# A change to a kernel

A Trainium2 kernel in raw Bass. Each change is traced through the code before it is run; then its result is given, and at the end why.

## The inputs

From the reference program:

~~~python
D_MODEL = 1024
BATCH = 1
SEQ = 256
DEPTH = 2
N_MIXERS = 3
GRID_W = 64
Q_BLOCK = 128
EPS = 1e-6
D_FF = 2816
FFN_RES = 0.5
DIFF_HEAD_DIM = 64
DIFF_HEADS = D_MODEL // (2 * DIFF_HEAD_DIM)
ROPE_THETA = 500000.0
ROPE_DIMS = DIFF_HEAD_DIM // 4
NA_HEAD_DIM = 64
NA_HEADS = D_MODEL // NA_HEAD_DIM
NA_WIN_H = 8
NA_WIN_W = 16
GQA_HEAD_DIM = 64
GQA_Q_HEADS = D_MODEL // GQA_HEAD_DIM
GQA_KV_HEADS = GQA_Q_HEADS // 4
AXIAL_THETA = 10000.0
N_A = len(range(0, DEPTH, N_MIXERS))
N_B = len(range(1, DEPTH, N_MIXERS))
N_C = len(range(2, DEPTH, N_MIXERS))
DEPTH_2 = 1
HEAD_DIM = 64
N_MOBA_HEADS = 8
N_FOX_HEADS = 8
MOBA_WIDTH = N_MOBA_HEADS * HEAD_DIM
FOX_WIDTH = N_FOX_HEADS * HEAD_DIM
MOBA_BLOCK = 256
MOBA_TOPK = 3
Q_CHUNK = 128
ROPE_DIM = HEAD_DIM // 4
D_FF_2 = 11 * D_MODEL // 4
CONV_WIDTH = 3
NORM_EPS = 1e-6
N_BRANCH = 2
NEG_INF = -1e30
IN_SPLITS = (MOBA_WIDTH, MOBA_WIDTH, MOBA_WIDTH, FOX_WIDTH, FOX_WIDTH, FOX_WIDTH, N_FOX_HEADS, N_BRANCH * D_MODEL)
def setup_inputs(seed=0):
    out = dict(first_inputs(seed))
    for name, value in second_inputs(seed + 1).items():
        if name != "x":
            out[name + "_2"] = value
    return out
def setup_inputs(seed=0):
    import zlib
    import numpy as np
    out = dict(_drawn_inputs(seed))
    spreads = {}
    factors = {'attn_norm_g_2': 8.0,
     'b_forget_2': 8.0,
     'b_gate_2': 5.538,
     'moba_q_norm_g_2': 8.0,
     'moba_k_norm_g_2': 8.0,
     'fox_q_norm_g_2': 8.0,
     'fox_k_norm_g_2': 8.0,
     'ffn_norm_g_2': 6.829,
     'ffn_conv_b_2': 8.0}
    for name, (base, spread) in spreads.items():
        noise = np.random.default_rng([zlib.crc32(name.encode()), seed]).standard_normal(out[name].shape)
        drawn = base * np.exp(spread * noise) if base else spread * noise
        out[name] = __import__('jax').numpy.asarray(drawn.astype(out[name].dtype))
    for name, factor in factors.items():
        out[name] = (out[name] * factor).astype(out[name].dtype)
    return out
~~~

## The kernel

This version passes the check below. Parts that the changes do not touch are left out, as marked.

~~~python
from contextlib import ExitStack
import concourse.bass as bass
from concourse import mybir
F32 = mybir.dt.float32
F32R = mybir.dt.float32r
ALU = mybir.AluOpType
ACT = mybir.ActivationFunctionType
AX_X = mybir.AxisListType.X
P = 128
S = 256
NT = S // P
D = 1024
# ... lines 13 to 18 left out
DMA2 = 32
# ... lines 20 to 37 left out
def build(nc, x, norm_g, ffn1_wg, ffn1_wu, ffn1_wd, ffn2_wg, ffn2_wu, ffn2_wd, diff_w_in, diff_w_out,
# ... lines 39 to 43 left out
    with ctx:
# ... lines 45 to 48 left out
        raw = sb("raw", [P, RING, 2, 512])
        whi = sb("whi", [P, RING, 2, 512], F32R)
# ... lines 51 to 126 left out
        ps = ctx.enter_context(nc.psum_tensor("ps", [P, 8, 512], F32))
        Y, Z = 0, 4
        scratch = nc.dram_tensor("rpb_scratch", (64, 508), F32, kind="Internal").ap()
        s_dma = [sem(f"unit_landed{i}") for i in range(RING)]
        s_hi = sem("hi_done")
# ... lines 132 to 226 left out
        def load(sp, n0, it, dsts_srcs):
            s = slot(n0)
            sp.wait_ge(s_lo, n0 + 1 + RING * it)
            for dst, src in dsts_srcs(raw[:, s]):
                sp.dma_start(dst, src).then_inc(s_dma[s], 16)
        def hi(act, n0, it=0):
            if isinstance(it, int) and n0 + RING * it >= N_UNITS:
                return
            s = slot(n0)
            act.wait_ge(s_dma[s], DMA2 * (n0 // RING + 1) + DMA2 * it)
            act.wait_ge(s_used, n0 + 1 + RING * it)
            nc.scalar.copy(whi[:, s], raw[:, s]).then_inc(s_hi, 1)
        def lo(dve, n0, it=0):
            if isinstance(it, int) and n0 + RING * it >= N_UNITS:
                return
            s = slot(n0)
            dve.wait_ge(s_hi, n0 + 1 + RING * it)
            nc.vector.tensor_tensor(wlo[:, s], raw[:, s], whi[:, s].bitcast(F32), ALU.subtract).then_inc(s_lo, 1)
        def mm3(outs, ahi, alo, s, i, start, stop):
            last = None
            for t in range(NT):
                c = slice(t * P, (t + 1) * P)
                nc.tensor.matmul(outs[t], ahi[:, c], whi[:, s, i], start=start, stop=False)
                nc.tensor.matmul(outs[t], ahi[:, c], wlo[:, s, i], start=False, stop=False)
                last = nc.tensor.matmul(outs[t], alo[:, c], whi[:, s, i], start=False, stop=stop)
            return last
        def rounded_first(pe, r, ins, s):
            pe.wait_ge(s_xh, XB[r] + 1)
            for i, (k, outs, start) in enumerate(ins):
                for t in range(NT):
                    c = slice(t * P, (t + 1) * P)
                    nc.tensor.matmul(outs[t], xhi[:, k, c], whi[:, s, i], start=start, stop=False)
                    nc.tensor.matmul(outs[t], xhi[:, k, c], wlo[:, s, i], start=False, stop=False)
            pe.wait_ge(s_xl, XB[r] + 1)
            for i, (k, outs, start) in enumerate(ins):
                for t in range(NT):
                    last = nc.tensor.matmul(outs[t], xlo[:, k, t * P:(t + 1) * P], whi[:, s, i], start=False, stop=False)
            last.then_inc(s_used, 1)
        def rounded_part(pe, n0, r, j, t):
            s, c, o = slot(n0 + j), slice(t * P, (t + 1) * P), ps[:, Y + t]
            pe.wait_ge(s_hi, n0 + j + 1)
            pe.wait_ge(s_xh, XB[r] + 4 * t + j + 1)
            for i in range(2):
                nc.tensor.matmul(o, xhi[:, 2 * j + i, c], whi[:, s, i], start=j == 0 and i == 0, stop=False)
# ... lines 271 to 273 left out
        def rest_part(pe, n0, r, j, t):
            s, c, o = slot(n0 + j), slice(t * P, (t + 1) * P), ps[:, Y + t]
            pe.wait_ge(s_xl, XB[r] + 4 * t + j + 1)
            for i in range(2):
                last = nc.tensor.matmul(o, xlo[:, 2 * j + i, c], whi[:, s, i], start=False, stop=j == UP - 1 and i == 1)
# ... lines 279 to 305 left out
        def first_of_all(pe, n0, mid):
            def rounded(j, t, part):
                s, c, o = slot(n0 + j), slice(t * P, (t + 1) * P), ps[:, Y + t]
                if part is whi:
                    pe.wait_ge(s_hi, n0 + j + 1)
# ... lines 311 to 313 left out
                for i in range(2):
                    nc.tensor.matmul(o, xhi[:, 2 * j + i, c], part[:, s, i], start=part is whi and j == 0 and i == 0, stop=False)
            rounded(0, 0, whi)
            rounded(0, 0, wlo)
            rest_part(pe, n0, 0, 0, 0)
            rounded(1, 0, whi)
# ... lines 320 to 322 left out
            rounded(0, 1, whi)
            rounded(1, 1, whi)
# ... lines 325 to 327 left out
            rounded(2, 0, whi)
# ... lines 329 to 332 left out
            rounded(2, 1, whi)
            rounded(2, 0, wlo)
            rounded(2, 1, wlo)
            rounded(3, 0, whi)
            rounded(3, 1, whi)
# ... lines 338 to 342 left out
        def held_rows(pe, units, base, r):
            for t in range(NT):
                c = slice(t * P, (t + 1) * P)
                for u, (n0, ahi, alo, ready) in enumerate(units):
# ... lines 347 to 353 left out
                    for i in range(2):
                        o = ps[:, base + 2 * t + i]
                        nc.tensor.matmul(o, ahi[:, c], whi[:, s, i], start=False, stop=False)
                        nc.tensor.matmul(o, ahi[:, c], wlo[:, s, i], start=False, stop=False)
                        last = nc.tensor.matmul(o, alo[:, c], whi[:, s, i], start=False, stop=end)
# ... lines 359 to 375 left out
        def last_rows(pe, n0, acts, base, ready=None):
            for u in range(2):
                pe.wait_ge(s_lo, RING + n0 + u + 1)
            for idx, u in ((0, 0), (1, 0), (0, 1), (1, 1), (2, 0), (2, 1), (3, 0), (3, 1)):
# ... lines 380 to 385 left out
                nc.tensor.matmul(o, ahi[:, c], whi[:, w, i], start=False, stop=False)
                nc.tensor.matmul(o, ahi[:, c], wlo[:, w, i], start=False, stop=False)
                last = nc.tensor.matmul(o, alo[:, c], whi[:, w, i], start=False, stop=u == 1)
# ... lines 389 to 397 left out
        def keep_warm(pe, count, out_):
            for _ in range(count):
                nc.tensor.matmul(out_, ident, ident, start=True, stop=True)
# ... lines 401 to 494 left out
        def next_dve(dve, r, gain, last):
# ... lines 496 to 498 left out
            for j in range(2):
                lo(dve, last - 1 + j + RING)
        def post_dve(dve, steps, q, last, r, gain):
            dve.wait_ge(s_gp, 16 * (q + 1))
            for t in range(NT):
# ... lines 504 to 511 left out
                if t == 0:
                    lo(dve, last - 2 + RING)
# ... lines 514 to 542 left out
        def gate_up(pe, n0, it, units=range(UP)):
            for j in units:
                col_unit(pe, n0 + j, it, j, [Z, Z + 1])
        def ffn_pe_with(pe, f, n0, r, turn, early=False, nr=None, mid=None):
# ... lines 547 to 576 left out
            keep_warm(pe, 6, ps[:, Z, 0:P])
# ... lines 578 to 634 left out
        def ffn_dve(dve, f, n0):
# ... lines 636 to 657 left out
            lo(dve, n0 + RING)
            gated(0, Y)
            for j in range(1, UP):
                lo(dve, n0 + RING + j)
            hidden(0, 0)
            hidden(0, 1)
            def body(it):
                for j in range(3):
                    lo(dve, n0 + RING + 4 + j, it)
                gated(it + 1)
                lo(dve, n0 + RING + 7, it)
                if not isinstance(it, int):
                    dve.wait_ge(s_hc, 2 * b + 2 * (it + 1) + 2)
                    turn_blocks(it + 1, range(2))
                    lo(dve, n0 + RING + 8, it)
                    turn_blocks(it + 1, range(2, 4))
                    lo(dve, n0 + RING + 9, it)
# ... lines 675 to 679 left out
                lo(dve, n0 + RING + 8, it)
# ... lines 681 to 710 left out
        def tops_dve(dve, n0, units=range(UP)):
            for j in units:
                lo(dve, n0 + RING + j)
# ... lines 714 to 734 left out
        def part_quarter(pe, n0, r, u, at):
# ... lines 736 to 739 left out
            nc.tensor.matmul(o, xhi[:, k, c], whi[:, s, i], start=k == 0, stop=False)
            nc.tensor.matmul(o, xhi[:, k, c], wlo[:, s, i], start=False, stop=False)
            last = nc.tensor.matmul(o, xlo[:, k, c], whi[:, s, i], start=False, stop=False)
# ... lines 743 to 1215 left out
        def conv_ffn_dve(dve, steps):
# ... lines 1217 to 1240 left out
            for j in range(4):
                lo(dve, n0 + RING + j)
# ... lines 1243 to 1245 left out
            def body(it):
                for j in range(3):
                    lo(dve, n0 + RING + 4 + j, it)
# ... lines 1249 to 1255 left out
                lo(dve, n0 + RING + 7, it)
                if not isinstance(it, int):
                    lo(dve, n0 + RING + 8, it)
                conv(it + 1)
                if not isinstance(it, int):
                    lo(dve, n0 + RING + 9, it)
# ... lines 1262 to 1264 left out
                for j in range(2):
                    hidden(it + 1, j)
                    lo(dve, n0 + RING + 8 + j, it)
# ... lines 1268 to 1318 left out
        def _(pool):
            steps = Steps(pool, s_p)
            pool.dma_start(rowsB[B_ATTN:B_ATTN + 8], attn_norm_g_2.rearrange("a (k c) -> (a k) c", c=P)).then_inc(s_rowsB, 16)
            pool.dma_start(rowsB[B_FFN:B_FFN + 8], ffn_norm_g_2.rearrange("a (k c) -> (a k) c", c=P)).then_inc(s_rowsB, 16)
            pool.dma_start(rowsB[B_SUB:B_SUB + 1], diff_subln).then_inc(s_rowsB, 16)
            pool.dma_start(rowsB[B_CONV:B_CONV + 66], ffn_conv_w_2.rearrange("a j (k c) -> (a j k) c", c=P)).then_inc(s_rowsB, 16)
            pool.dma_start(rowsB[B_CONV + 66:B_CONV + 88], ffn_conv_b_2.rearrange("a (k c) -> (a k) c", c=P)).then_inc(s_rowsB, 16)
            nc.gpsimd.memset(nh[:], -0.5).then_inc(s_nh, 1)
            pool.wait_ge(s_nh, 1)
            pre_pool(pool, steps, 0)
            pool.dma_start(cst[:, P:], const_pack[:, P:C_END]).then_inc(s_cst2, 16)
            nc.gpsimd.memset(pad, MASKED).then_inc(s_pad, 1)
            pool.wait_ge(s_pad, 1)
            for r in range(GR):
                src = bass.AP(na_rpb.tensor, (7 - r) * 31, [[15 * 31, NAH], [31, GR], [1, 31]])
                pool.dma_start(pad[r::GR, :, 48:79], src).then_inc(s_rp, 16)
            pool.wait_ge(s_rp, 16 * GR)
            nc.gpsimd.tensor_copy(padx.rearrange("p (x j) -> p j x", j=4), pad).then_inc(s_ilv, 1)
            pool.wait_ge(s_ilv, 1)
            pool.dma_start(scratch, padx).then_inc(s_scr, 16)
            pool.dma_start(win, const_pack[:, C_WIN:C_ALL].rearrange("p (w k) -> p w k", w=4)).then_inc(s_win, 16)
            pool.wait_ge(s_scr, 16)
            for i in range(64):
                w, cc = i // 16, i % 16
                if i % 8 == 0:
                    pool.wait_ge(s_ht, i // 8 + 1)
                src = bass.AP(scratch.tensor, 4 * (NW[w] // 4 - 16 * w - cc + GW - 1), [[508, 8], [8 * 508, 8], [1, P]])
                pool.dma_start(nab[cc::16, :, w], src).then_inc(s_nab, 16)
            pool.dma_start(lamv[:].rearrange("p a c -> p (a c)"), diff_lambda.rearrange("a b c -> a (b c)").broadcast_to([P, 4 * HD])).then_inc(s_lam, 16)
            for i, g in enumerate((moba_q_norm_g_2, moba_k_norm_g_2, fox_q_norm_g_2, fox_k_norm_g_2)):
                pool.dma_start(qkg[:, i], g.broadcast_to([P, HD])).then_inc(s_b2, 16)
            pool.dma_start(bfg[:], b_forget_2.broadcast_to([P, 8])).then_inc(s_b2, 16)
            pool.dma_start(wf[:], w_in_2[0, :, 3072:3080].rearrange("(k p) c -> p k c", p=P)).then_inc(s_wf, 16)
            post_pool(pool, steps, 0, 0.5)
            pre_pool(pool, steps, 1)
            zero_pool(pool, 0, 1)
            for g in range(4):
                pool.wait_ge(s_ss, g + 1)
                c = slice(4 * (g // 2), 4 * (g // 2) + 4)
                rstd(steps, ro[:, g % 2, c], sso[:, g % 2, c], P).then_inc(s_ro, 1)
            post_pool(pool, steps, 1, 1.0)
            pre_pool(pool, steps, 2)
            pool.wait_ge(s_nab, 16 * 64)
            pool.wait_ge(s_win, 16)
            for i in range(NAP):
                pool.wait_ge(s_used, used(n["f1"] + 3 * i))
                v = nab[:, i // 2, 2 * (i % 2):2 * (i % 2) + 2]
                nc.gpsimd.tensor_tensor(v, v, win[:, 2 * (i % 2):2 * (i % 2) + 2], ALU.add).then_inc(s_nar, 1)
            post_pool(pool, steps, 2, 0.5)
            pre_pool(pool, steps, 3)
            post_pool(pool, steps, 3, 0.5)
            pre_pool(pool, steps, 4)
            pool.wait_ge(s_rx, 5)
            nc.gpsimd.memset(qB[0:HD, :, :, HD:P], 0.0).then_inc(s_kz, 1)
            nc.gpsimd.memset(qB[HD:P, :, :, 0:HD], 0.0).then_inc(s_kz, 1)
            q_move_pool(pool)
            for half in range(2):
                na_values(pool, half, 1)
            post_pool(pool, steps, 4, 1.0)
            pre_pool(pool, steps, 5)
            post_pool(pool, steps, 5, 0.5)
            pool.dma_start(bgate, b_gate_2.rearrange("a b c -> a (b c)").broadcast_to([P, 2 * D])).then_inc(s_aux2, 16)
            pre_pool(pool, steps, 6)
            zero_pool(pool, 2, 6)
            nc.gpsimd.memset(lf4, 0.0).then_inc(s_one, 1)
            pool.wait_ge(s_one, 1)
            nc.gpsimd.memset(cL[HD:P].bitcast(F32), 1.0).then_inc(s_one, 1)
            pool.wait_ge(s_one, 2)
            nc.gpsimd.memset(cB[0:HD], 1.0).then_inc(s_one, 1)
            pool.wait_ge(s_one, 3)
            for t in range(NT):
                pool.wait_ge(s_ss, 4 + 2 * (t + 1))
                rstd(steps, ro[:, t], sso[:, t], HD).then_inc(s_ro, 1)
            pre_pool(pool, steps, 7)
            conv_ffn_pool(pool)
        @block.scalar
        def _(act):
            rows = norm_g.rearrange("i j (k c) -> (i j k) c", c=P)
            act.dma_start(rowsA[0:KT], rows[0:KT]).then_inc(s_rows, 16)
            act.dma_start(rowsA[KT:], rows[KT:]).then_inc(s_rowsA, 16)
# ... lines 1399 to 1405 stand in the diff
            split_act(act, 0, gainA(0, 0), 1, 0)
            hi(act, 2)
            split_act(act, 0, gainA(0, 0), 1, 1)
            hi(act, 3)
            act.wait_ge(s_gT, 2)
            nc.scalar.copy(gA[:, KT:], ps[:, Y + 2, KT:96])
            nc.scalar.copy(gB[:], ps[:, Y + 2, P:P + B_END]).then_inc(s_gev, 1)
            for s in s_x:
                act.wait_ge(s, 16)
            hi(act, 4)
            for t in range(NT):
                pre_act(act, 0, t)
            hi(act, 5)
            ffn_act(act, 0, n["f0"], 0)
            post_act(act, 0, 1, n["f0"] + 65, 0.5, 1, gainA(0, 2), 1)
            def na_qkv_act(n0, r):
                for e in range(4):
                    tops_act(act, n0 + UP * e)
                    evac_act(act, 1, n0, e, r, IN_ORDER)
                tops_act(act, n0 + UP * 4, range(2))
                na_k_act(act)
                tops_act(act, n0 + UP * 4, range(2, UP))
                evac_act(act, 1, n0, 4, r, IN_ORDER)
                hi(act, n0 + UP * 5 + RING)
                def between(i):
                    if i == 8:
                        evac_act(act, 1, n0, 5, r, IN_ORDER)
                    if i in (2, 4, 7):
                        hi(act, n0 + UP * 5 + RING + (2, 4, 7).index(i) + 1)
                    if i in (14, 18):
                        hi(act, n["out1"] + RING + i // 18)
                return between
            def qkv_act(m, n0, r):
                for e in range(5):
                    tops_act(act, n0 + UP * e)
                    evac_act(act, m, n0, e, r, IN_ORDER)
                if m == 0:
                    act.wait_ge(s_scr, 16)
                qT_act(act, m)
                kT_act(act, m)
                tops_act(act, n0 + UP * 5, range(1))
                def between(i):
                    if i == 10:
                        evac_act(act, m, n0, 5, r, IN_ORDER)
                    if i in (2, 6, 10):
                        hi(act, n0 + UP * 5 + RING + 1 + i // 4)
                    if i == 16:
                        act.wait_ge(s_sub, 1)
                        out_act(act, 2, 0, Y, 2, gain_sub)
                return between
            act.wait_ge(s_lsum, 1)
            nc.scalar.activation(lam[:, 2:4], lam[:, 0:2], ACT.Exp).then_inc(s_lexp, 1)
            attn_act(act, 0, "diff", qkv_act(0, n["qkv0"], 1))
            for j in range(2):
                hi(act, n["out0"] + RING + j)
            out_act(act, 2, 1, Z, 1, gain_sub)
            for j in range(2, 5):
                hi(act, n["out0"] + RING + j)
            post_act(act, 1, 2, n["out0"] + 7, 1.0, 3, gainA(0, 4), 2)
            ffn_act(act, 1, n["f1"], 2)
            post_act(act, 2, 3, n["f1"] + 65, 0.5, 4, gainA(1, 0), 3)
            ffn_act(act, 2, n["f2"], 3)
            post_act(act, 3, 4, n["f2"] + 65, 0.5, 5, gainA(1, 2), 4)
            na_act(act, n["qkv1"], na_qkv_act(n["qkv1"], 4))
            for j in range(2, 5):
                hi(act, n["out1"] + RING + j)
            post_act(act, 4, 5, n["out1"] + 7, 1.0, 7, gainA(1, 4), 5)
            ffn_act(act, 3, n["f3"], 5)
            post_act(act, 5, 6, n["f3"] + 65, 0.5, 8, gainB(B_ATTN), 6)
            n0, ng = n["qkv2"], n["gates"]
            act.wait_ge(s_wf, 16)
            nc.scalar.copy(wfx[:, :, 0:8], wf[:]).then_inc(s_wfh, 1)
            for e in range(4):
                tops_act(act, n0 + UP * e)
                evac_act(act, 2, n0, e, 6, B2_ORDER)
            act.wait_ge(s_qa, 16)
            act.wait_ge(s_qv, 16)
            for k in range(4):
                if k == 3:
                    act.wait_ge(s_ss, 5)
                nc.scalar.activation(sq4[k], qkv[:, k // 2, (k % 2) * 1536:(k % 2) * 1536 + D],
                                     ACT.Square).then_inc(s_sq, 1)
            tops_act(act, n0 + UP * 4)
            evac_act(act, 2, n0, 4, 6, B2_ORDER)
            tops_act(act, n0 + UP * 5)
            evac_act(act, 2, n0, 5, 6, B2_ORDER)
            act.wait_ge(s_fv, 2)
            nc.scalar.activation(lf[:, 1], lf[:, 1], ACT.Exp, scale=-1.0).then_inc(s_fe, 1)
            act.wait_ge(s_fe, 1)
            nc.scalar.activation(lf[:, 1], lf[:, 1], ACT.Ln, bias=1.0).then_inc(s_fe, 1)
            tops_act(act, ng)
            act.wait_ge(s_fc, 1)
            nc.scalar.copy(cH, ps[:, Y, 0:S]).then_inc(s_fh, 1)
            tops_act(act, ng + UP)
            qT_act(act, 2)
            tops_act(act, ng + 2 * UP, range(2))
            kT_act(act, 2)
            tops_act(act, ng + 2 * UP, range(2, UP))
            tops_act(act, ng + 3 * UP, range(1))
            nb, no = n["bra"] + RING, n["out2"] + RING
            def between_act(i):
                if i in (2, 3, 5):
                    hi(act, ng + 3 * UP + RING + (i + 1) // 2)
                if i == 14:
                    out_act(act, 9, 0, Y, 2)
                if i == 17:
                    hi(act, nb)
            def sigmoid(g):
                nc.scalar.activation(gates[:, :, g * D:(g + 1) * D], gates[:, :, g * D:(g + 1) * D],
                                     ACT.Sigmoid).then_inc(s_sg, 1)
            attn_act(act, 2, "b2", between_act)
            act.wait_ge(s_g, 8)
            sigmoid(0)
            hi(act, nb + 1)
            out_act(act, 9, 1, Z, 1)
            hi(act, nb + 2)
            hi(act, nb + 3)
            sigmoid(1)
            hi(act, nb + 4)
            hi(act, nb + 5)
            out_act(act, 10, 0, Y, 2)
            hi(act, nb + 6)
            hi(act, nb + 7)
            hi(act, no)
            out_act(act, 10, 1, Z + 2, 1)
            for j in range(1, 6):
                hi(act, no + j)
            split_act(act, 11, gainB(B_FFN), 0, 0)
            next_act(act, 11, gainB(B_FFN), 7, n["out2"] + 7)
            conv_ffn_act(act)
        @block.vector
# ... lines 1537 to 1544 stand in the diff
            split_dve(dve, 0, gainA(0, 0), 1, 0)
            lo(dve, 2)
            split_dve(dve, 0, gainA(0, 0), 1, 1)
            lo(dve, 3)
            for i in range(4, RING):
                lo(dve, i)
            dve.wait_ge(s_gev, 2)
            dve.wait_ge(s_rx, 1)
            ffn_dve(dve, 0, n["f0"])
            post_dve(dve, steps, 0, n["f0"] + 65, 1, gainA(0, 2))
            def na_qkv_dve(n0, r):
                for e in range(4):
                    for j in range(UP):
                        tops_dve(dve, n0 + UP * e, range(j, j + 1))
                        if e == 2:
                            q_turn_dve(dve, j)
                    evac_dve(dve, 1, n0, e, r, IN_ORDER)
                tops_dve(dve, n0 + UP * 4, range(2))
                na_k_dve(dve)
                tops_dve(dve, n0 + UP * 4, range(2, UP))
                evac_dve(dve, 1, n0, 4, r, IN_ORDER)
                lo(dve, n0 + UP * 5 + RING)
                def between(i):
                    if i == 8:
                        evac_dve(dve, 1, n0, 5, r, IN_ORDER)
                    if i in (3, 5, 8):
                        lo(dve, n0 + UP * 5 + RING + (3, 5, 8).index(i) + 1)
                    if i in (15, 17):
                        lo(dve, n["out1"] + RING + i // 17)
                return between
            def qkv_dve(m, n0, r, rotate):
                for e in range(4):
                    tops_dve(dve, n0 + UP * e)
                    evac_dve(dve, m, n0, e, r, IN_ORDER)
                if rotate:
                    dve.wait_ge(s_qa, 6 * m + 4)
                    dve.wait_ge(s_qv, 6 * m + 4)
                    dve.wait_ge(s_scr, 16)
                    rope_dve(dve, steps, 0, 32)
                tops_dve(dve, n0 + UP * 4)
                evac_dve(dve, m, n0, 4, r, IN_ORDER)
                kT_dve(dve, m)
                tops_dve(dve, n0 + UP * 5, range(1))
                def between(i):
                    if i == 10:
                        evac_dve(dve, m, n0, 5, r, IN_ORDER)
                    if i in (3, 7, 11):
                        lo(dve, n0 + UP * 5 + RING + (i + 1) // 4)
                    if i == 17:
                        out_dve(dve, 2, 0, Y, 2, gain_sub)
                return between
            dve.wait_ge(s_lam, 16)
            steps.done(nc.vector.tensor_tensor(lamp[:], lamv[:].rearrange("p (a b) c -> p a b c", b=2)[:, :, 0],
                                               lamv[:].rearrange("p (a b) c -> p a b c", b=2)[:, :, 1], ALU.mult))
            nc.vector.tensor_reduce(lam[:, 0:2], lamp[:], AX_X, ALU.add).then_inc(s_lsum, 1)
            dve.wait_ge(s_lexp, 1)
            steps.done(nc.vector.tensor_tensor(lam[:, 5:6], lam[:, 3:4], lam[:, 2:3], ALU.subtract))
            steps.done(nc.vector.tensor_scalar(lam[:, 4:5], lam[:, 5:6], -LAM_INIT, None, ALU.add))
            dve.wait_ge(s_gev, 2)
            nc.vector.tensor_scalar(gB[:, B_SUB:B_SUB + 1], gB[:, B_SUB:B_SUB + 1], 1.0 - LAM_INIT, None,
                                    ALU.mult).then_inc(s_sub, 1)
            dve.wait_ge(s_cst2, 16)
            attn_dve(dve, steps, 0, "diff", qkv_dve(0, n["qkv0"], 1, True))
            lo(dve, n["out0"] + RING)
            out_dve(dve, 2, 1, Z, 1, gain_sub)
            for j in range(1, 5):
                lo(dve, n["out0"] + RING + j)
            post_dve(dve, steps, 1, n["out0"] + 7, 3, gainA(0, 4))
            dve.wait_ge(s_rx, 3)
            ffn_dve(dve, 1, n["f1"])
            post_dve(dve, steps, 2, n["f1"] + 65, 4, gainA(1, 0))
            dve.wait_ge(s_rx, 4)
            ffn_dve(dve, 2, n["f2"])
            post_dve(dve, steps, 3, n["f2"] + 65, 5, gainA(1, 2))
            between = na_qkv_dve(n["qkv1"], 4)
            dve.wait_ge(s_nar, NAP)
            na_dve(dve, steps, between)
            for j in range(2, 5):
                lo(dve, n["out1"] + RING + j)
            post_dve(dve, steps, 4, n["out1"] + 7, 7, gainA(1, 4))
# ... lines 1625 to 1666 left out
            nc.vector.tensor_scalar(lf[:, 2], lf[:, 0], 0.0, None, ALU.min).then_inc(s_fv, 1)
            dve.wait_ge(s_fv, 1)
            nc.vector.scalar_tensor_tensor(out=lf[:, 1], in0=lf[:, 2], scalar=-2.0, in1=lf[:, 0],
                                           op0=ALU.mult, op1=ALU.add).then_inc(s_fv, 1)
            head_scale(1)
            dve.wait_ge(s_fe, 2)
            dve.wait_ge(s_one, 3)
            nc.vector.tensor_tensor(lf4.rearrange("p t (g c) -> p t g c", g=4)[:, :, :, 0:8],
                                    lf[:, 2].unsqueeze(2).broadcast_to([P, NT, 4, 8]),
                                    lf[:, 1].unsqueeze(2).broadcast_to([P, NT, 4, 8]), ALU.subtract).then_inc(s_fv, 1)
            tops_dve(dve, ng)
            dve.wait_ge(s_aux2, 16)
            gate_logits(0)
            rope_dve(dve, steps, 0, 16)
            dve.wait_ge(s_fh, 1)
            steps.done(nc.vector.tensor_copy(cL[0:32], cH[0:32].bitcast(F32)))
            steps.done(nc.vector.tensor_tensor(cL[32:64], ps[32:64, Y, 0:S], cH[32:64].bitcast(F32), ALU.subtract))
            steps.done(nc.vector.tensor_scalar(cB[64:96], cH[64:96].bitcast(F32), -1.0, None, ALU.mult))
            nc.vector.tensor_tensor(cB[96:128], cH[96:128].bitcast(F32), ps[96:128, Y, 0:S], ALU.subtract).then_inc(s_fcv, 1)
            tops_dve(dve, ng + UP)
            gate_logits(1)
            tops_dve(dve, ng + 2 * UP, range(2))
            kT_dve(dve, 2)
            tops_dve(dve, ng + 2 * UP, range(2, 3))
            gate_logits(2)
            tops_dve(dve, ng + 2 * UP, range(3, UP))
            nb = n["bra"] + RING
            def between_dve(i):
                if i in (1, 3, 4, 9):
                    lo(dve, ng + 3 * UP + RING + (1, 3, 4, 9).index(i))
                if i == 5:
                    gate_logits(3)
                if i == 15:
                    out_dve(dve, 9, 0, Y, 2)
            def merged(half):
                for t in range(NT):
                    idx, c = 2 * half + t, slice(half * 512, (half + 1) * 512)
                    dve.wait_ge(s_used, used(n["brb"] + 2 * half + 1))
                    if idx >= 2:
                        dve.wait_ge(s_src, SB[10] + idx - 1)
                    steps.done(nc.vector.tensor_tensor(sqa[:, t * 512:(t + 1) * 512], gates[:, t, D + c.start:D + c.stop],
                                                       ps[:, (Z if half else Z + 2) + t], ALU.mult))
                    nc.vector.tensor_tensor(osb[:, t, c], osb[:, t, c], sqa[:, t * 512:(t + 1) * 512], ALU.add).then_inc(s_src, 1)
            attn_dve(dve, steps, 2, "b2", between_dve)
            lo(dve, nb)
            out_dve(dve, 9, 1, Z, 1)
            lo(dve, nb + 1)
            dve.wait_ge(s_used, used(n["bra"] + 3))
            dve.wait_ge(s_sg, 1)
            for t in range(NT):
                steps.done(nc.vector.tensor_tensor(osb[:, t], gates[:, t, 0:D], bank(Y + 2 * t), ALU.mult))
            lo(dve, nb + 2)
            lo(dve, nb + 3)
            dve.wait_ge(s_sg, 2)
            merged(0)
            lo(dve, nb + 4)
            out_dve(dve, 10, 0, Y, 2)
            lo(dve, nb + 5)
            merged(1)
            lo(dve, nb + 6)
            out_dve(dve, 10, 1, Z + 2, 1)
            lo(dve, nb + 7)
            for j in range(5):
                lo(dve, n["out2"] + RING + j)
            def first_tile():
                lo(dve, n["out2"] + RING + 5)
                split_dve(dve, 11, gainB(B_FFN), 0, 0)
            add_dve(dve, 7, n["out2"] + 7, first_tile)
            next_dve(dve, 11, gainB(B_FFN), n["out2"] + 7)
            conv_ffn_dve(dve, steps)
        @block.tensor
        def _(pe):
            pe.sem_inc(s_used, RING)
            pe.wait_ge(s_cst, 16)
            keep_warm(pe, 5, ps[:, Y + 3, 0:P])
            pe.wait_ge(s_rows, 16)
            nc.tensor.transpose(ps[:, Y + 2, 0:KT], rowsA[0:KT], ident[0:KT, 0:KT]).then_inc(s_gT, 1)
            def turn_rows():
                pe.wait_ge(s_rowsB, 80)
                pe.wait_ge(s_rowsA, 16)
# ... lines 1747 to 1754 stand in the diff
                for e in range(1, 5):
                    chunk_pe(pe, m, n0, e, range(UP))
                pe.wait_ge(s_qr, 1)
                pe.wait_ge(s_cst2, 16)
                pe.wait_ge(s_qa, 6 * m + 4)
                pe.wait_ge(s_qv, 6 * m + 4)
                qk_turn(pe, m, kind, 0)
                chunk_pe(pe, m, n0, 5, range(1))
                qk_turn(pe, m, kind, 1)
                no = n0 + 24
                def between(i):
                    if i == 1:
                        chunk_pe(pe, m, n0, 5, range(1, 2))
                    if i in (3, 5, 7, 9):
                        last_chunk_half(pe, n0 + UP * 5 + (i + 1) // 4 + 1, (i + 1) // 4 + 1, (i - 3) // 2 % 2, Z + 2, Z + 3)
                    if i == 15:
                        turn_out(pe, 2, o_sb, 0, Y, 2)
                    if i == 18:
                        part_unit(pe, no, 2, 0, 0, (Y, Y + 2))
                return between
            def na_qkv_pe(n0, r):
                first_chunk(pe, n0, r)
                for e in (1, 2):
                    chunk_pe(pe, 1, n0, e, range(UP))
                chunk_pe(pe, 1, n0, 3, range(UP))
                chunk_pe(pe, 1, n0, 4, range(2))
                pe.wait_ge(s_qa, 6 + 4)
                pe.wait_ge(s_qv, 6 + 4)
                qk_turn(pe, 1, "na", 1)
                chunk_pe(pe, 1, n0, 4, range(2, UP))
                pe.wait_ge(s_qtd, 1)
                pe.wait_ge(s_kta, 4 + 3)
                pe.wait_ge(s_ktv, 4 + 3)
                chunk_pe(pe, 1, n0, 5, range(1))
                def between(i):
                    if i in (0, 1, 2, 3, 5, 6):
                        at = i + 2 - i // 5
                        last_chunk_half(pe, n0 + UP * 5 + at // 2, at // 2, at % 2, Y, Y + 2)
                    if i == 10:
                        pe.wait_ge(s_qa, 12)
                        pe.wait_ge(s_qv, 12)
                    if 10 <= i < 18:
                        part_quarter(pe, n0 + 24, 6, (i - 10) // 4, (i - 10) % 4)
                return between
            def last_chunk_half(pe, n0, j, i, b0, b1):
                s = slot(n0)
                pe.wait_ge(s_lo, RING + n0 + 1)
                last = mm3([ps[:, b0], ps[:, b1]], xhi[:, 2 * j + i], xlo[:, 2 * j + i], s, i, False, j == UP - 1 and i == 1)
                if i == 1:
                    last.then_inc(s_used, 1)
            attn_pe(pe, 0, "diff", qkv_pe(0, n["qkv0"], 1, "diff"))
            part_unit(pe, n["out0"], 2, 1, 0, (Y, Y + 2))
            part_unit(pe, n["out0"], 2, 2, 0, (Y + 1, Y + 3))
            turn_out(pe, 2, o_sb, 1, Z, 1)
            part_unit(pe, n["out0"], 2, 3, 0, (Y + 1, Y + 3))
            end_rows(pe, n["out0"], 2, 3)
            ffn_pe(pe, 1, n["f1"], 3, 4)
            ffn_pe(pe, 2, n["f2"], 4, 5)
            na_pe(pe, na_qkv_pe(n["qkv1"], 5))
            part_unit(pe, n["out1"], 6, 2, 0, (Y + 1, Y + 3))
            part_unit(pe, n["out1"], 6, 3, 0, (Y + 1, Y + 3))
            end_rows(pe, n["out1"], 6, 7)
            ffn_pe(pe, 3, n["f3"], 7, 8)
            n0, ng = n["qkv2"], n["gates"]
            def gate_pe(c, units):
                if c < 2:
                    pe.wait_ge(s_qa, 17 + c)
                    pe.wait_ge(s_qv, 17 + c)
                else:
                    pe.wait_ge(s_g, 2 * (c - 1))
                for j in units:
                    col_unit(pe, ng + UP * c + j, 0, j, [Z + 2 * (c % 2), Z + 2 * (c % 2) + 1])
            def forget_logits(t):
                c = slice(t * P, (t + 1) * P)
                o = ps[:, Y, t * 16:t * 16 + 16]
                for k in range(KT):
                    nc.tensor.matmul(o, xhi[:, k, c], wfx[:, k], start=k == 0, stop=False)
                    ins = nc.tensor.matmul(o, xlo[:, k, c], wfx[:, k], start=False, stop=k == KT - 1)
                ins.then_inc(s_fz, 1)
            first_chunk(pe, n0, 8)
# ... lines 1835 to 1927 left out
~~~

## The check

Each version is built for the chip and then run in the instruction-level simulator with its race detector on. The run must end, and the outputs must be finite and agree with the reference within bounds. A version can fail by a data race, a semaphore race, a deadlock, NaN or inf, wrong values, a read of memory that it has not written, or a refusal by the build. The simulator fills memory that was never written with NaN and refuses most reads of bytes that still belong to an earlier tile.

## Change 1, to the kernel above

~~~diff
--- before.py
+++ after.py
@@ -1399,7 +1399,6 @@
             act.wait_ge(s_gT, 1)
             nc.scalar.copy(gA[:, 0:KT], ps[:, Y + 2, 0:KT]).then_inc(s_gev, 1)
             act.wait_ge(s_gev, 1)
-            hi(act, 0)
             split_act(act, 0, gainA(0, 0), 0, 0)
             split_act(act, 0, gainA(0, 0), 0, 1)
             hi(act, 1)
@@ -1537,8 +1536,10 @@
         def _(dve):
             steps = Steps(dve, s_v)
             dve.sem_inc(s_lo, RING)
+            dve.wait_ge(s_dma[0], DMA2)
+            nc.vector.tensor_copy(whi[:, 0], raw[:, 0]).then_inc(s_hi, 1)
+            lo(dve, 0)
             dve.wait_ge(s_gev, 1)
-            lo(dve, 0)
             split_dve(dve, 0, gainA(0, 0), 0, 0)
             lo(dve, 1)
             split_dve(dve, 0, gainA(0, 0), 0, 1)
@@ -1747,8 +1748,8 @@
                 nc.tensor.transpose(ps[:, Y + 2, 0:96], rowsA, ident[0:96, 0:96])
                 nc.tensor.transpose(ps[:, Y + 2, P:P + B_END], rowsB, ident[0:B_END, 0:B_END]).then_inc(s_gT, 1)
             turn_half(pe, 0, 0, 0)
+            keep_warm(pe, 2, ps[:, Y + 3, 0:P])
             turn_half(pe, 0, 0, 1)
-            keep_warm(pe, 2, ps[:, Y + 3, 0:P])
             ffn_pe(pe, 0, n["f0"], 0, 1, turn_rows)
             def qkv_pe(m, n0, r, kind):
                 first_chunk(pe, n0, r)
~~~

### Trace

1. The diff by hunk.
   - Hunk 1 (ACT): `hi(act, 0)` is removed. It held a wait on `s_dma[0]` >= 32, a wait on `s_used` >= 1, a copy `raw[:, 0]` to `whi[:, 0]`, and one `s_hi` increment.
   - Hunk 2 (DVE): a wait on `s_dma[0]` >= `DMA2`, a `tensor_copy` into `whi[:, 0]` with `.then_inc(s_hi, 1)`, and `lo(dve, 0)` moved ahead of `dve.wait_ge(s_gev, 1)`.
   - Hunk 3 (PE): `keep_warm(pe, 2, ps[:, Y + 3, 0:P])` moves between the two `turn_half` calls. It touches bank 3.

2. Is the new copy legal, and does it see landed data? The operands are SBUF to SBUF, [P, 2, 512], F32 in and F32R out, and VectorE may write SBUF. `load` issues DMAs that add 16 each to `s_dma[s]`, and `DMA2 = 32` is the same threshold `hi` forms for n0 = 0: `DMA2 * (0 // RING + 1)` = 32. The raw bytes are therefore complete. The dropped `s_used` >= 1 wait guarded reuse of slot 0. For the first unit there is no earlier reader, and `pe.sem_inc(s_used, RING)` met it at once. Nothing is lost there.

3. Is the total of `s_hi` kept? One increment left ACT and one arrived on DVE, so unit n0 still ends the count at n0 + 1. Later thresholds are reachable. `lo(dve, 0)` waits for `s_hi` >= 1, which DVE's own preceding copy supplies, so no cycle arises. The move ahead of `s_gev` waits only on the weight DMA. The first loads wait on `s_lo` >= n0 + 1, covered by `dve.sem_inc(s_lo, RING)`, which still comes first.

4. Who increments `s_hi`, and in what order? Before the change every increment came from ACT: unit 0, 1, 2 in queue order, so the value 1 meant unit 0. Now two engines do it:
   - DVE: wait `s_dma[0]` >= 32, copy unit 0, +1.
   - ACT: wait `s_gev` >= 1 (ACT's own increment), `split_act(..., 0, 0)`, `split_act(..., 0, 1)`, then `hi(act, 1)`, which waits `s_dma[1]` >= 32 and `s_used` >= 2, copies, +1.

   Is ACT's increment ordered after DVE's? `s_used` is already RING from PE's `sem_inc`. `s_dma[1]` is a different semaphore from `s_dma[0]`. The Trainium skill's DMA page says completion is not FIFO per issuing engine, and unit 1 having landed does not establish that DVE has copied unit 0. Even with both landed, nothing printed in `hi(act, 1)` waits for DVE. The bodies of `split_act` and `turn_half` are left out. The printed inputs to the splits are PE transposes and gains evacuated by ACT itself, with no visible DVE product. Before `split_dve(..., 0, 0)` DVE produces nothing but unit 0's halves.

5. Which waits can then be met wrongly? Take DVE being delayed: ACT finishes `hi(act, 1)` and `s_hi` becomes 1.
   - PE in `rounded(0, 0, whi)` has `pe.wait_ge(s_hi, n0 + j + 1)` = 1. It passes and the matmul reads `whi[:, 0]`, which DVE may not have written.
   - DVE in `lo(dve, 0)` waits for 1. ACT's increment satisfies it while DVE's copy into `whi[:, 0]` is still in its pipe, and the skill's VectorE page says the drain does not make a same-engine read after write safe.

   The value 1 is reachable through either of two unordered increments. That is a semaphore race, with unprotected reads of `whi[:, 0]` behind it.

6. Do the higher thresholds suffer too? `lo(dve, 1)` waits for 2. Only two increments can exist until ACT goes on to `hi(act, 2)`, which ACT can do without DVE as far as the printed lines show. If it can, units 1 and 2 from ACT would bring `s_hi` to 2 without unit 0, though unit 1 is then done. The fault thus lies in the shared counter as a whole, most plainly at 1.

7. Does the moved warm-up damage anything? It writes columns 0:P of bank Y + 3 with `start=True`, and previously ran after both turns, so any data in those columns from either turn would already have been overwritten. The earlier five warm-ups use the same bank on the same in-order TensorE. The order of the `turn_half` calls and of their increments is kept. No new fault is visible in this hunk.

8. Weighing: counts, operands, deadlock and the PSUM move close. What stays open is `s_hi` with increments from DVE and ACT that nothing printed orders, while PE and DVE wait for 1 as proof of unit 0. The detector should object to this wait before any value is compared. A data race report on `whi[:, 0]` is the nearest alternative, and a hidden DVE wait inside the split path is the only way to a pass. The forecast is a semaphore race.

Verdict before the run: it fails with a semaphore race (chance of passing: 8 in 100).

### Result

The version failed with a semaphore race.

~~~text
SemaphoreRace: Activation (I-1450) increments semaphore 106:hi_done from 1 to 2 and is not ordered after DVE (I-3144)'s wait for it >= 1, which can be met by DVE (I-3142) (incremented it to 1) and also by this update: on hardware the wait may pass after either.
~~~

## Trying a fix

Steps 4 and 5 found this. DVE (I-3142) is the new `tensor_copy`, DVE (I-3144) the wait in `lo(dve, 0)`, and Activation (I-1450) the increment in `hi(act, 1)`. ACT must wait for `s_hi` >= 1 first, which also covers PE's waits.

~~~diff
--- before.py
+++ after.py
@@ -1402,4 +1402,5 @@
             split_act(act, 0, gainA(0, 0), 0, 0)
             split_act(act, 0, gainA(0, 0), 0, 1)
+            act.wait_ge(s_hi, 1)
             hi(act, 1)
             split_act(act, 0, gainA(0, 0), 1, 0)
~~~

Only DVE's copy can meet ACT's new wait, so every ACT increment of `s_hi` follows the one that a wait for 1 counts. Later counts keep ACT's queue order, and no total changes. DVE's copy needs only the first weight load, so no cycle appears. The remaining risk is a left-out wait that used `s_hi` >= 1 as proof of ACT's earlier gain copy, or a fault from the moved warm-up. Both look unlikely. Chance of passing: 88 in 100.

The patched version passed the check.

The pass confirms that the wait removes the reported race; it was not run on a chip, and no run tested the moved `keep_warm` alone. The patch cures the fault. It gives up the freedom of `hi(act, 1)` to run before DVE's copy of unit 0. The cause's "ACT must wait for `s_hi` >= 1" is too strict: `act.wait_ge(s_lo, RING + 1)` would also order it, through DVE's `lo(dve, 0)`.

## Why change 1 failed

An increment that a wait for at least a count did not count is safe if it is ordered after that wait, or after the increments that the wait counted. The message states only the first way; the second is a settled point of the tools, and the patch uses it. Before the change, ACT's queue order protected these lines. A chip can be harmed: ACT may finish `hi(act, 1)` before DVE's copy of unit 0, and DVE could then read `whi[:, 0]` before its own copy has written it; so could PE, unless one of its left-out waits depends on DVE (not run).

The trace in hindsight. Steps 4 and 5 decided it, and both hold: two engines raise `s_hi`, and ACT has no wait on DVE before `hi(act, 1)`.

Step 4 rested on the left-out bodies of `split_act` and `turn_half`, and said so; the result settles that they give no such order. Step 3's "unit n0 still ends the count at n0 + 1" is false for the changed version: only the total is kept, and ACT's unit 1 could bring the count to 1. Step 6 is wrong that a wait for 2 was open by the rule, since the increment in `hi(act, 2)` was ordered after DVE's, through left-out waits of `split_act` and `turn_half`. Its conclusion that the fault lies in the counter as a whole goes too far: DVE gives only one increment, so a count of 2 or more always includes ACT's increment for the unit waited for, and only the wait for 1 could let a reader in too early. In the patched version ACT's wait for 1 puts all the increments in one order. The passing run also leaves the legality of the new copy and the moved `keep_warm`, closed in steps 2 and 7, without objection in the simulator.

To carry over. When one producer of a counting semaphore is moved to another engine, check that the remaining producer's next increment is ordered after the moved one, or after every wait that relies on the moved one; a correct total does not show which unit a threshold stands for.
